# A change to a kernel

A Trainium2 kernel in raw Bass. Each change is traced through the code before it is run; then its result is given, and at the end why.

## The inputs

From the reference program:

~~~python
D_MODEL = 1024
BATCH = 1
SEQ = 512
DEPTH = 1
CHUNK = 64
MIX_WIDTH = D_MODEL
POOL_WIDTH = D_MODEL // 2
POOL_GROUPS = 4
POOL_GROUP_DIM = POOL_WIDTH // POOL_GROUPS
POOL_WINDOWS = (2, 4, 8, 16)
GDN_WIDTH = MIX_WIDTH - POOL_WIDTH
GDN_HEADS = 4
GDN_HEAD_DIM = GDN_WIDTH // GDN_HEADS
CONV_WIDTH = 4
D_FF = 4 * D_MODEL
EPS = 1e-6
IN_WIDTH = POOL_WIDTH + 4 * GDN_WIDTH + 2 * GDN_HEADS
DEPTH_2 = 2
N_MIXERS = 2
NEG_INF = -1e30
FORCE_SCORE = 1e9
N_HEADS = 16
HEAD_DIM = 64
N_KV_GROUPS = 4
HEADS_PER_GROUP = N_HEADS // N_KV_GROUPS
ATTN_WIDTH = N_HEADS * HEAD_DIM
KV_WIDTH = N_KV_GROUPS * HEAD_DIM
CMP_BLOCK = 32
CMP_STRIDE = 16
CMP_HIDDEN = 256
SEL_BLOCK = 64
SEL_TOPK = 16
WINDOW = 512
Q_BLOCK = 64
NSA_IN = ATTN_WIDTH + 6 * KV_WIDTH + 3 * N_HEADS + ATTN_WIDTH
SSM_WIDTH = D_MODEL
SSM_GROUP = 16
SSM_GROUPS = SSM_WIDTH // SSM_GROUP
SSM_STATE = 64
SCAN_CHUNK = 128
DT_MIN = 1e-3
DT_MAX = 1e-1
_drawn_inputs = setup_inputs
def setup_inputs(seed=0):
    out = dict(first_inputs(seed))
    for name, value in second_inputs(seed + 1).items():
        if name != "x":
            out[name + "_2"] = value
    return out
def setup_inputs(seed=0):
    import zlib
    import numpy as np
    out = dict(_drawn_inputs(seed))
    spreads = {}
    factors = {'norm_mix': 3.092,
     'gdn_norm': 7.112,
     'norm_mlp': 3.416,
     'l0_norm_2': 7.109,
     'l0_cmp_k_pe_2': 8.0,
     'l0_cmp_v_pe_2': 34.094,
     'l1_norm_2': 27.38,
     'l1_log_dt_2': 83.176,
     'l1_lambda_re_2': 200.0,
     'l1_lambda_im_2': 70.744,
     'l1_b_re_2': 139.92,
     'l1_b_im_2': 133.24,
     'l1_c_re_2': 130.688,
     'l1_c_im_2': 111.784,
     'final_norm_2': 23.804}
    for name, (base, spread) in spreads.items():
        noise = np.random.default_rng([zlib.crc32(name.encode()), seed]).standard_normal(out[name].shape)
        drawn = base * np.exp(spread * noise) if base else spread * noise
        out[name] = __import__('jax').numpy.asarray(drawn.astype(out[name].dtype))
    for name, factor in factors.items():
        out[name] = (out[name] * factor).astype(out[name].dtype)
    return out
~~~

## The kernel

This version passes the check below. Parts that the changes do not touch are left out, as marked.

~~~python
import numpy as np
import concourse.bass as bass
from concourse import mybir
from contextlib import ExitStack
STOP = 99
D = 1024
T = 512
KT = D // 128
TT = T // 128
EPS = 1e-6
NEG = -1e30
NHG = 4
CH = 64
NCH = T // CH
FT = 4 * D // 128
PAD = 16
PW = T + PAD
# ... lines 18 to 22 left out
NCMP = (T - CMPB) // CMPS + 1
# ... lines 24 to 28 left out
NPAIR = SG // 2
SLOTS = dict(inp=20, out=8, up0=16, down0=16, up1=16, down1=16, nsa=16, val=4, zed=8, nout=8, sin=16, glu=16, sout=8)
TILES = dict(inp=20, out=8, up0=16, down0=8, up1=16, down1=8, nsa=16, val=4, zed=8, nout=8, sin=16, glu=16, sout=8)
def bases(counts):
    at, out = 0, {}
# ... lines 34 to 37 left out
SLOT0, NSLOT = bases(SLOTS)
# ... lines 39 to 51 left out
def build(nc, A, scratch, out_dram):
# ... lines 53 to 58 left out
    with ctx:
        def sb(name, shape):
            return ctx.enter_context(nc.sbuf_tensor(name, shape, f32))
        def sem(name):
            return ctx.enter_context(nc.semaphore(name))
        f32r = mybir.dt.float32r
        plan = [nc.sbuf_base + -nc.sbuf_base % 64]
        def place(name, shape, dtype=f32, over=None, at=0):
            size = 4 * int(np.prod(shape[1:]))
            if over is None:
                start = plan[0]
                plan[0] += size + -size % 64
            else:
                start = PLACE[over] + at
            PLACE[name] = start
            return nc.alloc_sbuf_tensor_at(name, shape, dtype, offset=start)
        PLACE = {}
        KB = 1024
        hT = place("hT", [128, KT, T])
        uT = place("uT", [128, KT, T])
        mixT = place("mixT", [128, KT, T])
        uH = place("uH", [128, KT, T], f32r, over="uT")
        uL = place("uL", [128, KT, T], f32r, over="mixT")
        RING_FF = 4
        RING = 4
        raw = place("raw", [128, RING, 512])
        wh = place("wh", [128, RING, 512], f32r)
        wl = place("wl", [128, RING, 512], f32r)
        bigA = place("bigA", [128, 16704])
        bigB = place("bigB", [128, 16384])
# ... lines 89 to 100 stand in the diff
            return consts[:, a:a + CONST_W[name]]
        def param(name):
            a = PARAM_AT[name]
            return params[:, a:a + PARAM_W[name]]
        def view(t, at, *dims):
            n = int(np.prod(dims))
            v = t[:, at:at + n]
            if len(dims) == 2:
                return v.rearrange("p (a b) -> p a b", b=dims[1])
            if len(dims) == 3:
                return v.rearrange("p (a b c) -> p a b c", b=dims[1], c=dims[2])
            return v
        uflat = uT[:, :, :].rearrange("p a b -> p (a b)")
        ident, ones = const("ident"), const("ones")
        projT = view(bigA, 0, 20, PW)
        qkvT = view(bigA, 20 * PW, 12, T)
        GA = TT * NHG * 128
        arr = [view(bigB, i * GA, TT, NHG * 128) for i in range(8)]
        brr = [view(bigA, 4 * PW + i * GA, TT, NHG * 128) for i in range(3)]
        urr = [view(uflat, i * GA, TT, NHG * 128) for i in range(2)]
        dec, kd, kbe, vb, Mm, aiT, Aa, Xx = arr
        A2, A2T, A4 = brr
        A4T, Rr = urr
        kcT, val, AT, A8, Yy, Bm32, Bm64, aS = kbe, vb, Xx, Aa, A2, A2T, A4, A2
        gB = Mm
        abS = small[:, 0:32].rearrange("p (t c) -> p t c", c=8)
        w_ab = small[:, 32:96]
        gx, ga, ge, gl, gg, bta, gc, eg, ekd, beg = (small[:, 96 + 16 * i:112 + 16 * i] for i in range(10))
        nalog = small[:, 256:272]
        egl = small[:, 272:304]
# ... lines 131 to 137 stand in the diff
        pooled = view(bigB, 4096, 4, T)
        eps_ap, one_ap, zero_ap = small[:, 304:305], small[:, 305:306], small[:, 307:308]
        nsT = view(bigA, 0, 16, T)
        zsT = view(bigA, 8192, KT, T)
        vtok = view(bigA, 12288, TT, 512)
        relu, squared = view(bigB, 8192, 4, T), view(bigB, 10240, 4, T)
        swapped = view(bigB, 8192, 4, T)
        blk = [view(bigB, 10240 + 1984 * i, NG, CMPB // 2, NCMP) for i in range(2)]
        kcmp = view(bigA, 16320, 2, NCMP)
        vcmp = bigA[0:NCMP, 16384:16384 + NG * DH]
        w1 = [bigB[:, 0:4096], bigB[:, 4096:8192]]
        w2 = [bigB[:, 14208:14336], bigB[:, 14336:14464]]
        w_gate = bigB[:, 14464:14848]
        hid = [view(bigB, 14848 + 248 * i, 2, NG, NCMP) for i in range(2)]
# ... lines 152 to 161 left out
        UNITS = [(t, half, qt) for t in range(KT) for half in range(2) for qt in range(TT)]
# ... lines 163 to 166 left out
        yF = view(bigB, 8192, KT, T)
        yD = view(bigB, 12288, KT, T)
        ptab = ([view(bigA, 12288 + 288 * i, 9, NPAIR) for i in range(2)]
                + [view(consts, CONST_AT["dist"] + 288 * i, 9, NPAIR) for i in range(2)])
        pk = [bigA[:, 13440 + 32 * i:13472 + 32 * i] for i in range(16)]
        BWT = [view(bigB, 4096 * i, NPAIR, 128) for i in range(2)]
        Tm = view(bigB, 4096, SG // 2, 128)
        Kl = bigB[0:SC, 0:4096].rearrange("p (g c) -> p g c", c=128)
        Eri = [view(bigB, 8192 + 2048 * i, NPAIR, NC8) for i in range(2)]
        tmpS = [bigB[:, 12288 + 1024 * i:13312 + 1024 * i] for i in range(2)]
        rho = view(bigB, 12288, NPAIR, NC8)
        rot = [bigB[:, 2048 * i:2048 * i + 2048] for i in range(2)]
        bc = [view(bigB, 14336 + 512 * i, NPAIR, SC) for i in range(4)]
        CA = [view(uflat, 0, NPAIR, 128), view(mixT[:, :, :].rearrange("p a b -> p (a b)"), 0, NPAIR, 128)]
        mag = view(bigA, 13952, 9, NPAIR)
# ... lines 182 to 193 stand in the diff
        cs_sub = sem("cmp_max_subtracted")
        cs_mm, cs_x, cs_exp, cs_p, cs_t, cs_ev = (sem(f"cmp_{n}") for n in
                                                  ("scores", "shifted", "exp", "probs", "transposed", "probsT"))
        ds_ready = sem("slopes_ready")
        at_qk, at_s, at_m, at_e, at_p, at_t, at_ev, at_v, at_o = (sem(f"att_{n}") for n in
# ... lines 199 to 208 left out
        t_zero, t_in = sem("lag_matrix_zero"), sem("lag_matrix_filled")
        y_mm, y_ev, y_stored, y_in, y_d, y_act, y_g = (sem(f"y_{n}") for n in (
            "product", "evicted", "stored", "regrouped", "skip", "gelu", "split"))
        glu_s, glu_m, glu_lead, glu_o = sem("glu_sigmoid"), sem("glu_gated"), sem("glu_lead"), sem("glu_out")
        y_lead = sem("y_lead")
# ... lines 214 to 220 stand in the diff
        half_used = sem("half_used")
        x_full, x_lead = sem("x_full"), sem("x_lead")
        tile_evicted = sem("tile_evicted")
        rms_sq, rms_sum, rms_std, rms_out = sem("rms_squares"), sem("rms_sum"), sem("rms_std"), sem("rms_out")
        dvc = sem("dve_chain")
        acc_ = sem("act_chain")
        pads0 = sem("pads_zero")
        ab_ready, ab_copied = sem("ab_ready"), sem("ab_copied")
        pooled_done, pool_mm, pool_out = sem("pooled"), sem("pool_product"), sem("pool_out")
        conv_step, conv_silu = sem("conv_step"), sem("conv_silu")
        l2_sq, l2_sum, l2_std, l2_out = sem("l2_squares"), sem("l2_sum"), sem("l2_std"), sem("l2_out")
        gate_a, gate_b = sem("gate_scalar_engine"), sem("gate_vector_engine")
        gate_mm = sem("gate_cumsum")
        row_mm, row_dec, row_exp, dec_exp = sem("row_sums"), sem("row_masked"), sem("row_exp"), sem("decay_ready")
        qd_done = sem("q_decayed")
# ... lines 236 to 244 stand in the diff
        ROUNDS = ["attn", "attnT", "ktok", "vtok", "gram", "AT", "A2", "A2T", "R2", "A4", "A4T", "R4",
                  "A8", "R8", "X32", "Y32", "R32", "X64", "Y64", "R64", "val", "kcT"]
        def hd(x, tt, h):
            return x[:, tt, h * 128:(h + 1) * 128]
        @block.sync
        def _(sp):
            for j in range(RING):
                sp.dma_start(raw[:, j, :], A["wstream"][j]).then_inc(half_loaded[j], 16)
            with sp.Fori(1, LIM // RING) as m:
                for j in range(RING):
                    sp.wait_ge(half_split, m * RING + j - RING + 1)
                    sp.dma_start(raw[:, j, :], A["wstream"][m * RING + j]).then_inc(half_loaded[j], 16)
            if STOP < 99:
                for q in (s_wab, s_wpool, s_param, s_const):
                    sp.wait_ge(q, 16)
        @block.tensor
        def _(pe):
            u_parts = (uH, uL)
# ... lines 263 to 267 left out
            def product(out, left, right, first, last):
                (lh, ll), (rh, rl) = left, right
                pe.matmul(out, lh, rh, start=first, stop=False)
                pe.matmul(out, lh, rl, start=False, stop=False)
                return pe.matmul(out, ll, rh, start=False, stop=last)
            def half_slot(out, n, j, right, first, last, ready=None):
                pe.wait_ge(half_split, n + 1)
                for k in range(4):
                    if ready is not None:
                        pe.wait_ge(ready[0], ready[1] + k + 1)
# ... lines 278 to 280 left out
            def tile_group(name, m, x, first=False, ready=None):
                for t in range(4):
                    if not first:
                        pe.wait_ge(tile_evicted, m * 4 + TILE0[name] + t - 3)
                    for h in range(2):
                        half_slot(ps[:, t, :], m * 8 + 2 * SLOT0[name] + 2 * t + h, (2 * t + h) % RING,
                                  lambda k: (x[0][:, h * 4 + k, :], x[1][:, h * 4 + k, :]), h == 0, h == 1,
                                  (ready[0], ready[1] + 4 * h) if ready is not None and t == 0 else None)
            def linear(name, x=(uH, uL), first=False, ready=None):
                tile_group(name, 0, x, first=first, ready=ready)
                with pe.Fori(1, TILES[name] // 4) as m:
                    tile_group(name, m, x)
            pe.wait_ge(s_const, 16)
            rms_pe(0)
# ... lines 295 to 306 stand in the diff
                pe.wait_ge(pooled_done, g + 1)
                pe.wait_ge(tile_evicted, TILES["inp"])
                pe.matmul(ps[:, g, :], w_pool[:, g, :], pooled[:, g, :], start=True, stop=True).then_inc(pool_mm, 1)
            for i in range(8):
                pe.wait_ge(l2_sq, i + 1)
                if i < 1:
# ... lines 313 to 319 stand in the diff
            pe.matmul(ps[:, 0, 16:32], const("block"), gg, start=True, stop=True)
            for c in range(2):
                i = pe.matmul(ps[:, 0, 32 + 16 * c:48 + 16 * c], const("half")[:, 128 * c:128 * c + 128], gg,
                              start=True, stop=True)
            i.then_inc(gate_mm, 1)
            for tt in range(TT):
# ... lines 326 to 328 left out
                for h in range(NHG):
# ... lines 330 to 332 left out
            if STOP <= 2:
# ... lines 334 to 364 left out
            for r, name in enumerate(ROUNDS):
                for tt in range(TT):
                    if r:
                        pe.wait_ge(rnd_ev, 4 * (r - 1) + tt + 1)
                    for h in range(NHG):
# ... lines 370 to 376 left out
            if STOP <= 3:
                return
            pe.wait_ge(rnd_ev, 4 * len(ROUNDS))
            pe.wait_ge(qd_done, TT)
            for c in range(NCH):
# ... lines 382 to 397 stand in the diff
                    o = ps[:, 5 + 2 * half, h * CH:(h + 1) * CH]
                    pe.matmul(o, S[:, h * 128:(h + 1) * 128], qkvT[:, h, c * CH:(c + 1) * CH], start=True, stop=False)
                    i = pe.matmul(o, vnew[P, h * 128:(h + 1) * 128],
                                  aiT[P, tt, h * 128 + 64 * half:h * 128 + 64 * half + 64], start=False, stop=True)
# ... lines 402 to 411 stand in the diff
                pe.wait_ge(ff_room, RING_FF + FT // 2 * (part + 1))
                with pe.Fori(0, 2) as m:
                    for t in range(4):
                        pe.wait_ge(tile_evicted, m * 4 + TILE0[f"down{part}"] + t - 3)
                        for h in range(4):
                            half_slot(ps[:, t, :], m * 16 + 2 * SLOT0[f"down{part}"] + 4 * t + h, h,
# ... lines 418 to 420 left out
            if STOP <= 4:
                return
            linear("nsa", ready=(rms_out, 3 * KT))
            pe.wait_ge(tile_evicted, TILE0["val"])
            for k in range(KT):
                pe.wait_ge(half_split, 2 * SLOT0["val"] + k + 1)
                for tt in range(TT):
                    tok = slice(tt * 128, (tt + 1) * 128)
# ... lines 429 to 440 stand in the diff
            pe.wait_ge(s_w1, 32)
            for x in range(2):
                pe.wait_ge(blk_done, x + 1)
                for ht in range(2):
                    for l in range(CMPB // 2):
# ... lines 446 to 451 left out
            for half in range(2):
                for ht in range(2):
                    i = pe.matmul(ps[64 * half:64 * half + 64, 7, 0:2 * NCMP], w2[0][:, ht * 64:(ht + 1) * 64],
# ... lines 455 to 464 left out
            for tt in range(TT):
                if tt >= 2:
                    pe.wait_ge(cs_x, tt - 1)
                for t in range(KT):
                    for half in range(2):
                        P = slice(64 * half, 64 * half + 64)
# ... lines 471 to 483 left out
            def scores(u):
                t, half, qt = UNITS[u]
                P = slice(64 * half, 64 * half + 64)
# ... lines 487 to 493 left out
            def turn(u):
                t, half, qt = UNITS[u]
# ... lines 496 to 502 left out
            def values(u):
                t, half, qt = UNITS[u]
# ... lines 505 to 550 left out
            def lag_kernel(m):
                if m >= 2:
                    pe.wait_ge(k_ev, m - 1)
                for q in range(4):
                    for half in range(2):
                        pair = m * 4 + q
                        P = slice(64 * half, 64 * half + 64)
# ... lines 558 to 565 left out
            def chunk_outputs(m):
                if m >= 2:
                    pe.wait_ge(y_ev, m - 1)
                for q in range(8):
                    for half in range(2):
                        pair = m * 8 + q
                        g = 2 * pair + half
                        P = slice(64 * half, 64 * half + 64)
# ... lines 574 to 601 left out
        def _(act):
# ... lines 603 to 610 left out
            act.dma_start(w_ab, A["w_ab"]).then_inc(s_wab, 16)
            act.dma_start(bigB[:, 0:512], A["w_pool"]).then_inc(s_wpool, 16)
            def rms_act(n):
                for k in range(KT):
                    act.activation(uT[:, k, :], hT[:, k, :], ACT.Square).then_inc(rms_sq, 1)
                act.wait_ge(rms_sum, n + 1)
                act.activation(rms[:, :], ps[:, 4, :], ACT.Sqrt, scale=1.0 / D, bias=eps_ap).then_inc(rms_std, 1)
            full = [0]
            def lead(dst):
                n = full[0]
                full[0] += 1
                act.wait_ge(x_full, n + 1)
                act.activation(dst, xs[:, n % 2, :], ACT.Copy).then_inc(x_lead, 1)
            act.wait_ge(s_x, 16)
            act.wait_ge(pads0, 3)
            rms_act(0)
            for k in range(KT):
                lead(uH[:, k, :])
            def evict(name, lo, hi, f):
                with act.Fori(lo // 4, hi // 4) as m:
# ... lines 631 to 651 stand in the diff
                    act.wait_ge(l2_out, i - 1)
                act.activation(l2n[:, i % 2, :], ps[:, 4 + i % 2, :], ACT.Sqrt, bias=eps_ap).then_inc(l2_std, 1)
            act.wait_ge(gate_b, 1)
            own(act.activation(ge, ga, ACT.Exp, scale=-1.0))
            act.activation(gl, ge, ACT.Ln, bias=one_ap).then_inc(gate_a, 1)
# ... lines 657 to 660 left out
            act.activation(egl, ps[:, 0, 32:64], ACT.Exp).then_inc(gate_a, 1)
            act.activation(ekd, gl, ACT.Exp).then_inc(gate_a, 1)
            for tt in range(TT):
                act.wait_ge(row_dec, tt + 1)
                for h in range(NHG):
                    i = act.activation(hd(dec, tt, h), hd(dec, tt, h), ACT.Exp, bias=gc[:, tt * 4 + h:tt * 4 + h + 1])
                i.then_inc(dec_exp, 1)
# ... lines 668 to 673 stand in the diff
                act.wait_ge(sc_o, c + 1)
                src = ps[:, 5 + 2 * (c % 2), 0:NHG * CH].rearrange("p (h c) -> p h c", c=CH)
                act.activation(gdnO[:, :, c * CH:(c + 1) * CH], src, ACT.Copy).then_inc(sc_oe, 1)
            act.wait_ge(sc_oe, NCH)
            sq = urr[1].rearrange("p a b -> p (a b)")
            for h in range(NHG):
# ... lines 680 to 688 stand in the diff
                act.dma_start(w1[x], A[f"cmp_{n}_w1"]).then_inc(s_w1, 16)
                act.dma_start(w2[x], A[f"cmp_{n}_w2"]).then_inc(s_w2, 16)
            act.dma_start(w_gate, A["w_gate"]).then_inc(s_wgate, 16)
            for k in range(KT):
                lead(uH[:, k, :])
            for part in range(2):
                name = f"up{part}"
                if part:
                    act.wait_ge(tile_evicted, TILE0[name])
                with act.Fori(0, FT // 8) as m:
                    for j in range(4):
                        act.wait_ge(half_used, m * 8 + 2 * SLOT0[name] + 2 * j + 2)
                        act.activation(relu[:, j, :], ps[:, j, :], ACT.Relu).then_inc(tile_evicted, 1)
                        act.wait_ge(tile_evicted, m * 4 + TILE0[name] + j + 1)
                        act.wait_ge(ff_room, m * 4 + part * FT // 2 + j + 1)
                        act.activation(squared[:, j, :], relu[:, j, :], ACT.Square).then_inc(ff_sq, 1)
                        act.wait_ge(ff_sq, m * 4 + part * FT // 2 + j + 1)
                        act.activation(ffH[:, m * 4 + j, :], squared[:, j, :], ACT.Copy).then_inc(ff_lead, 1)
# ... lines 707 to 716 left out
            act.wait_ge(half_used, 2 * SLOT0["val"] + KT)
            for tt in range(TT):
                act.activation(vtok[:, tt, :], ps[:, tt, :], ACT.Copy).then_inc(tile_evicted, 1)
            act.wait_ge(g_mm, 1)
            act.activation(small[:, 308:500], ps[:, 5, 0:192], ACT.Sigmoid).then_inc(g_out, 1)
            act.wait_ge(tile_evicted, TILE0["nsa"] + 16)
# ... lines 723 to 736 left out
            for n in range(16):
                act.wait_ge(cs_t, n + 1)
                tt, b = n // 4, n % 4
                act.activation(pcT[:, b * 4:b * 4 + 4, tt * 128:(tt + 1) * 128],
                               ps[0:NCMP, 4 + n % 2, :].rearrange("p (h q) -> p h q", q=128), ACT.Copy).then_inc(cs_ev, 1)
            for n in range(len(UNITS) + 2):
                if n < len(UNITS):
                    t, half, qt = UNITS[n]
                    W = (qt + 1) * 128
                    act.wait_ge(at_m, n + 1)
                    for b in range(2):
                        i = act.activation(prob[:, n % 3, b, 0:W], prob[:, n % 3, b, 0:W], ACT.Exp,
                                           bias=anmax[:, n % 3, b:b + 1], accum_out=asum[:, n % 3, b:b + 1])
                    i.then_inc(at_e, 1)
                if n >= 2:
# ... lines 752 to 756 left out
                    act.activation(probT[:, u % 3, :, 0:W], ps[:, 4:6, 0:W], ACT.Copy).then_inc(at_ev, 1)
# ... lines 758 to 770 left out
            act.activation(pk[7], pk[5], ACT.Sin, scale=0.5).then_inc(ssm_a, 1)
            act.wait_ge(tile_evicted, TILE0["nout"] + 8)
# ... lines 773 to 775 left out
            def store_b(c):
                for ri in range(2):
                    for q in range(2):
                        act.wait_ge(bt_mm, c * 4 + ri * 2 + q + 1)
                        act.activation(BWT[ri].rearrange("p g c -> p (g c)")[:, (c * 8 + q * 4) * 128:(c * 8 + q * 4 + 4) * 128],
                                       ps[:, 4 + q, :], ACT.Copy).then_inc(bt_ev, 1)
# ... lines 782 to 796 left out
            for n in range(8):
                q, ri = n // 2, n % 2
                act.wait_ge(w_mm, n + 1)
                act.activation(wri[ri].rearrange("p g c -> p (g c)")[:, q * 512:(q + 1) * 512], ps[:, 4 + n % 2, :], ACT.Copy).then_inc(w_ev, 1)
            act.wait_ge(rot_in, 1)
            def store_kernel(m):
                act.wait_ge(k_mm, m + 1)
                n = m % 4
                act.activation(Kl[:, n * 8:n * 8 + 8, :].rearrange("p (q h) c -> p h q c", h=2),
                               ps[0:SC, m % 2 * 2:m % 2 * 2 + 2, :].rearrange("p h (q c) -> p h q c", c=128),
                               ACT.Copy).then_inc(k_ev, 1)
            def fill_lags(part):
                act.wait_ge(k_ev, (part + 1) * 4)
                for j in range(FR):
                    act.dma_start(Tm[112 - 16 * j:128 - 16 * j, :, 16 * j:128], Kl[:, :, 0:128 - 16 * j]).then_inc(t_in, 16)
            def store_y(part):
                for m in range(2 * part, 2 * part + 2):
                    act.wait_ge(y_mm, m + 1)
                    act.activation(uc[:, m * 16:m * 16 + 16, :].rearrange("p (q h) c -> p h q c", h=2),
                                   ps[:, 4 + m % 2 * 2:6 + m % 2 * 2, :].rearrange("p h (q c) -> p h q c", c=NC8),
                                   ACT.Copy).then_inc(y_ev, 1)
                act.wait_ge(y_ev, 2 * part + 2)
                act.dma_start(scratch["y"][part], uc[:, part * 32:part * 32 + 32, :]).then_inc(y_stored, 16)
            def load_y(part):
                act.wait_ge(y_stored, 16 * part + 16)
# ... lines 822 to 826 left out
            def gelu(part):
                for k in range(4 * part, 4 * part + 4):
# ... lines 829 to 831 left out
                    act.activation(uH[:, k, :], yD[:, k, :], ACT.Copy).then_inc(y_lead, 1)
# ... lines 833 to 848 left out
            with act.Fori(0, 4) as m:
                for x in range(2):
                    act.wait_ge(half_used, m * 8 + 2 * SLOT0["glu"] + 4 * x + 4)
                    act.wait_ge(tile_evicted, m * 4 + TILE0["glu"] + 2 * x - 2)
                    act.activation(sg[:, x, :], ps[:, 2 * x + 1, :], ACT.Sigmoid).then_inc(glu_s, 1)
                for x in range(2):
                    act.wait_ge(glu_m, m * 2 + x + 1)
                    act.activation(mH[:, m * 2 + x, :], gprod[:, x, :], ACT.Copy).then_inc(glu_lead, 1)
# ... lines 857 to 862 left out
        def _(pool):
            def split_weights(lo, hi):
                hi = min(hi, LIM)
                if hi <= lo:
                    return
                with pool.Fori(lo // RING, hi // RING) as m:
                    for j in range(RING):
                        pool.wait_ge(half_loaded[j], m * 16 + 16)
                        if lo:
                            pool.wait_ge(half_used, m * RING + j - RING + 1)
                        pool.tensor_tensor(wh[:, j, :], raw[:, j, :], zero_ap.to_broadcast([128, 512]), ALU.add).then_inc(half_lead, 1)
                        pool.wait_ge(half_lead, m * RING + j + 1)
                        pool.tensor_tensor(wl[:, j, :], raw[:, j, :], wh[:, j, :].bitcast(f32), ALU.subtract).then_inc(half_split, 1)
            pool.memset(projT[:, :, 0:PAD], 0.0).then_inc(pads0, 1)
            pool.memset(eps_ap, EPS).then_inc(pads0, 1)
# ... lines 878 to 886 stand in the diff
            for n in range(NH):
                t, half = n // 2, n % 2
                if n >= 2:
                    pool.wait_ge(at_s, 4 * (n - 1))
                pool.tensor_scalar(dsl[:, n % 2, :], const("dist"), const("slope")[:, half * 8 + t:half * 8 + t + 1], 0.0,
                                   ALU.mult, ALU.add).then_inc(ds_ready, 1)
            split_weights(2 * SLOT0["nout"] + RING, 2 * SLOT0["glu"])
            pool.wait_ge(tables, 1)
            pool.wait_ge(half_used, 2 * SLOT0["glu"])
            for c in range(4):
                gs = slice(16 + c * 4, 20 + c * 4)
# ... lines 898 to 912 left out
        def _(dve):
# ... lines 914 to 919 left out
            def rest(dst, leading):
                n = split[0]
                split[0] += 1
                dve.wait_ge(x_lead, n + 1)
                return dve.tensor_tensor(dst, xs[:, n % 2, :], leading.bitcast(f32), ALU.subtract)
            def rms_dve(n, weight, dst):
                dve.wait_ge(rms_std, n + 1)
                own(dve.reciprocal(rms[:, :], rms[:, :]))
                for k in range(KT + 1):
                    if k < KT:
                        if dst is None:
# ... lines 931 to 934 left out
                            i.then_inc(x_full, 1)
# ... lines 936 to 939 left out
                    if k and dst is None:
                        rest(uL[:, k - 1, :], uH[:, k - 1, :]).then_inc(rms_out, 1)
            def residual(name):
                with dve.Fori(0, 2) as m:
                    for j in range(4):
                        per = 2 * SLOTS[name] // TILES[name]
                        dve.wait_ge(half_used, (m * 4 + j + 1) * per + 2 * SLOT0[name])
                        dve.tensor_tensor(hT[:, m * 4 + j, :], hT[:, m * 4 + j, :], ps[:, j, :], ALU.add).then_inc(tile_evicted, 1)
# ... lines 948 to 967 left out
            with dve.Fori(0, 12) as n:
# ... lines 969 to 971 left out
                dve.tensor_scalar(y, projT[:, n + 4, PAD - 3:PW - 3], cw[:, bass.ds(n * CONV, 1)], None, ALU.mult).then_inc(conv_step, 1)
                for i in range(1, CONV):
                    dve.wait_ge(conv_step, n * 4 + i)
                    dve.scalar_tensor_tensor(y, projT[:, n + 4, PAD - 3 + i:PW - 3 + i], cw[:, bass.ds(n * CONV + i, 1)], y,
                                             ALU.mult, ALU.add).then_inc(conv_step, 1)
            dve.wait_ge(ab_ready, 1)
# ... lines 978 to 997 left out
            dve.tensor_tensor(gl, ps[:, 0, 16:32], gc, ALU.subtract).then_inc(gate_b, 1)
# ... lines 999 to 1001 left out
            for tt in range(TT):
                dve.wait_ge(row_mm, tt + 1)
                dve.scalar_tensor_tensor(dec[:, tt, :].rearrange("p (h c) -> p h c", c=128),
                                         ps[:, 4 + tt, :].rearrange("p (h c) -> p h c", c=128), -1.0, mneg,
                                         ALU.mult, ALU.add).then_inc(row_dec, 1)
# ... lines 1007 to 1014 left out
            for r, name in enumerate(ROUNDS):
                for tt in range(TT):
# ... lines 1017 to 1051 left out
                    elif name == "A8":
                        dve.tensor_copy(A8[:, tt, :], p)
                        i = masked(Bm64, tt, "low64")
                    else:
                        dst = {"A2": A2, "A2T": A2T, "A4": A4, "X32": Xx, "X64": Xx, "Y32": Yy, "Y64": Yy,
                               "val": val, "kcT": kcT}[name]
                        i = dve.tensor_copy(dst[:, tt, :], p)
                    i.then_inc(rnd_ev, 1)
                if name == "attn":
                    dve.wait_ge(row_exp, TT)
                    for tt in range(TT):
                        q = qkvT[:, 0:4, tt * 128:(tt + 1) * 128]
# ... lines 1064 to 1100 stand in the diff
            for part in range(2):
                with dve.Fori(0, FT // 8) as m:
                    for j in range(4):
                        dve.wait_ge(ff_lead, m * 4 + part * FT // 2 + j + 1)
                        dve.tensor_tensor(ffL[:, m * 4 + j, :], squared[:, j, :], ffH[:, m * 4 + j, :].bitcast(f32),
                                          ALU.subtract).then_inc(ff_room, 1)
                residual(f"down{part}")
            rms_dve(2, "norm_final", hT)
            rms_dve(3, "l0_norm", None)
            if STOP <= 4:
                return
            dve.wait_ge(swapped_in, 8 * 16)
            for x, name in enumerate(("kpe", "vpe")):
                for g in range(NG):
                    for par in range(2):
                        P = slice(64 * par, 64 * par + 64)
# ... lines 1117 to 1131 left out
            for tt in range(TT):
                cols = slice(tt * NCMP, (tt + 1) * NCMP)
# ... lines 1134 to 1136 left out
                dve.tensor_tensor(two, two, ps[:, tt % 2 * 2:tt % 2 * 2 + 2, 0:8 * NCMP], ALU.add).then_inc(cs_x, 1)
                dve.wait_ge(cs_x, tt + 1)
                own(dve.tensor_reduce(cm, pc[tt], AX.X, ALU.max))
                dve.tensor_tensor(pc[tt], pc[tt], wide(cm), ALU.subtract).then_inc(cs_sub, 1)
            for tt in range(TT):
                cols = slice(tt * NCMP, (tt + 1) * NCMP)
# ... lines 1143 to 1149 left out
            def shift(u):
                t, half, qt = UNITS[u]
# ... lines 1152 to 1164 left out
            def weigh(u):
                t, half, qt = UNITS[u]
# ... lines 1167 to 1173 left out
            def finish(t):
# ... lines 1175 to 1177 left out
                dve.tensor_tensor(xs[:, t % 2, :], ps[:, 6 + t % 2, :], zsT[:, t, :], ALU.mult).then_inc(x_full, 1)
            def finish_rest(t):
                rest(uL[:, t, :], uH[:, t, :]).then_inc(at_o, 1)
# ... lines 1181 to 1289 left out
            dve.wait_ge(half_used, 2 * SLOT0["sin"] + 32)
            for c in range(2):
# ... lines 1292 to 1301 left out
                dve.tensor_tensor(o[1], tv[0], tv[1], ALU.subtract).then_inc(ca_done, 1)
# ... lines 1303 to 1314 left out
            dve.tensor_tensor(wf[1], wf[1], rot[0], ALU.subtract).then_inc(rot_in, 1)
# ... lines 1316 to 1323 left out
            dve.tensor_tensor(wf[1], wf[1], Ef[1], ALU.add).then_inc(x_done, 1)
            for part in range(2):
                dve.wait_ge(y_in, (part + 1) * 32 * 16)
                if part:
                    dve.wait_ge(k_mm, 8)
                for k in range(4 * part, 4 * part + 4):
# ... lines 1330 to 1332 left out
                    dve.scalar_tensor_tensor(o, u_, param("d_skip")[:, k:k + 1], y_, ALU.mult, ALU.add).then_inc(y_d, 1)
                for k in range(4 * part, 4 * part + 4):
                    dve.wait_ge(y_lead, k + 1)
                    dve.tensor_tensor(uL[:, k, :], yD[:, k, :], uH[:, k, :].bitcast(f32), ALU.subtract).then_inc(y_g, 1)
            with dve.Fori(0, 4) as m:
                for x in range(2):
                    dve.wait_ge(glu_s, m * 2 + x + 1)
                    dve.tensor_tensor(gprod[:, x, :], ps[:, 2 * x, :], sg[:, x, :], ALU.mult).then_inc(tile_evicted, 2)
                    dve.wait_ge(tile_evicted, m * 4 + TILE0["glu"] + 2 * x + 2)
                    dve.tensor_tensor(gprod[:, x, :], gprod[:, x, :], szT[:, m * 2 + x, :], ALU.mult).then_inc(glu_m, 1)
                for x in range(2):
                    dve.wait_ge(glu_lead, m * 2 + x + 1)
                    dve.tensor_tensor(mL[:, m * 2 + x, :], gprod[:, x, :], mH[:, m * 2 + x, :].bitcast(f32),
                                      ALU.subtract).then_inc(glu_o, 1)
# ... lines 1347 to 1349 left out
def constants():
# ... lines 1351 to 1366 left out
    tok = p[:, :, None] + 128 * np.arange(TT)[None, :, None]
# ... lines 1368 to 1381 left out
def lay_out(i):
    a = {}
    w_in = i["w_in"][0]
    nsa = i["l0_w_in_2"]
# ... lines 1386 to 1392 left out
    val = v_both.reshape(4, 2, 128, 512).transpose(0, 2, 1, 3).reshape(4, 128, 1024)
# ... lines 1394 to 1410 left out
    pair = lambda v: v.reshape(NPAIR, 128, -1).transpose(1, 0, 2).reshape(128, -1)
# ... lines 1412 to 1443 left out
~~~

## The check

Each version is built for the chip and then run in the instruction-level simulator with its race detector on. The run must end, and the outputs must be finite and agree with the reference within bounds. A version can fail by a data race, a semaphore race, a deadlock, NaN or inf, wrong values, a read of memory that it has not written, or a refusal by the build. The simulator fills memory that was never written with NaN and refuses most reads of bytes that still belong to an earlier tile.

## Change 1, to the kernel above

~~~diff
--- before.py
+++ after.py
@@ -89,12 +89,14 @@
         ffH = place("ffH", [128, FT // 2, T], f32r, over="bigA")
         ffL = place("ffL", [128, FT // 2, T], f32r, over="bigA", at=32 * KB)
         mH = place("mH", [128, KT, T], f32r, over="bigB")
-        mL = place("mL", [128, KT, T], f32r, over="bigB", at=16 * KB)
+        mL = place("mL", [128, KT, T], f32r, over="bigB", at=32 * KB)
         consts = place("const_table", [128, NCONST])
         params = place("param_table", [128, NPARAM])
         rms = place("rms", [128, T])
         xs = place("xs", [128, 2, T])
         small = place("small", [128, 704])
+        wabH, wabL = place("wabH", [128, 64], f32r), place("wabL", [128, 64], f32r)
+        wgH, wgL = (place(n, [128, 384], f32r, over="bigB", at=4 * (15360 + 384 * i)) for i, n in enumerate(("wgH", "wgL")))
         ps = ctx.enter_context(nc.psum_tensor("ps", [128, 8, 512], f32))
         def const(name):
             a = CONST_AT[name]
@@ -131,7 +133,7 @@
         Sst = view(mixT[:, :, :].rearrange("p a b -> p (a b)"), 4 * T, 2, 512)
         vnew = mixT[:, 6, :]
         l2n = mixT[:, 4:6, :]
-        sqb = urr
+        sq_qk = view(bigB, 12288, 8, T)
         gdnO = view(uflat, 0, NHG, T)
         w_pool = view(bigB, 0, 4, 128)
         ptmp = [bigB[:, 1024:1024 + PW], bigB[:, 2048:2048 + PW]]
@@ -182,12 +184,12 @@
         mag8 = small[:, 308:340]
         rK = [small[:, 340 + 32 * i:372 + 32 * i] for i in range(6)]
         baS = [bigA[:, 14240 + 1024 * i:15264 + 1024 * i] for i in range(2)]
-        sg = view(bigB, 8192, 2, T)
-        gprod = view(bigB, 9216, 2, T)
+        sg = view(bigB, 4096, 2, T)
+        gprod = view(bigB, 5120, 2, T)
         s_w1 = sem("cmp_w1_loaded")
         swapped_in = sem("halves_swapped")
         s_w2 = sem("cmp_w2_loaded")
-        s_wgate = sem("w_gate_loaded")
+        s_wgate, wgate_split = sem("w_gate_loaded"), sem("w_gate_split")
         g_mm, g_out = sem("gate_product"), sem("gates_ready")
         blk_done, cmp_h, cmp_act, cmp_mm, cmp_out = (sem(f"compress_{n}") for n in
                                                      ("windows", "hidden", "silu", "product", "ready"))
@@ -214,7 +216,7 @@
         s_x = sem("x_loaded")
         s_const = sem("consts_loaded")
         s_param = sem("params_loaded")
-        s_wab = sem("w_ab_loaded")
+        s_wab, wab_split = sem("w_ab_loaded"), sem("w_ab_split")
         s_wpool = sem("w_pool_loaded")
         half_loaded = [sem(f"half{j}_loaded") for j in range(RING)]
         half_lead, half_split = sem("half_lead"), sem("half_split")
@@ -236,9 +238,9 @@
         rnd_mm, rnd_ev = sem("round_product"), sem("round_evicted")
         sc_k, sc_v, sc_u, sc_s, sc_o, sc_oe = (sem(f"scan_{n}") for n in
                                               ("k_state", "v_new", "update", "state", "out", "out_copied"))
-        go_sq, go_sum, go_std, go_out = sem("gdn_squares"), sem("gdn_sum"), sem("gdn_std"), sem("gdn_out")
+        go_sq, go_sum, go_std = sem("gdn_squares"), sem("gdn_sum"), sem("gdn_std")
         ff_sq, ff_lead, ff_room = sem("ff_squared"), sem("ff_lead"), sem("ff_places_freed")
-        m_split = sem("mixed_split")
+        m_lead, m_split = sem("mixed_lead"), sem("mixed_split")
         out_done = sem("out_written")
         LIM = {1: 40, 2: 40, 3: 40, 4: 184, 5: 256}.get(STOP, 2 * NSLOT)
         block = ctx.enter_context(nc.Block())
@@ -295,12 +297,12 @@
             linear("inp", first=True, ready=(rms_out, 0))
             if STOP <= 1:
                 return
-            pe.wait_ge(s_wab, 16)
+            pe.wait_ge(wab_split, 2)
             for tt in range(TT):
                 for k in range(KT):
-                    for part in range(2):
-                        i = pe.matmul(ps[:, 5, tt * 8:(tt + 1) * 8], u_parts[part][:, k, tt * 128:(tt + 1) * 128].bitcast(f32),
-                                      w_ab[:, k * 8:(k + 1) * 8], start=k == 0 and part == 0, stop=k == KT - 1 and part == 1)
+                    tok = slice(tt * 128, (tt + 1) * 128)
+                    i = product(ps[:, 5, tt * 8:(tt + 1) * 8], (uH[:, k, tok], uL[:, k, tok]),
+                                (wabH[:, k * 8:(k + 1) * 8], wabL[:, k * 8:(k + 1) * 8]), k == 0, k == KT - 1)
             i.then_inc(ab_ready, 1)
             pe.wait_ge(s_wpool, 16)
             for g in range(4):
@@ -313,7 +315,7 @@
                     pe.wait_ge(ab_copied, 1)
                 if i >= 2:
                     pe.wait_ge(l2_std, i - 1)
-                pe.matmul(ps[:, 4 + i % 2, :], ones, uT[:, i, :], start=True, stop=True).then_inc(l2_sum, 1)
+                pe.matmul(ps[:, 4 + i % 2, :], ones, sq_qk[:, i, :], start=True, stop=True).then_inc(l2_sum, 1)
             pe.wait_ge(gate_b, 2)
             pe.wait_ge(pool_out, 4)
             pe.matmul(ps[:, 0, 0:16], const("cumsum"), gg, start=True, stop=True)
@@ -382,16 +384,18 @@
                 tt, half = c // 2, c % 2
                 P = slice(64 * half, 64 * half + 64)
                 S = Sst[:, c % 2, :]
-                pe.wait_ge(sc_s, c + 1)
-                for h in range(NHG):
-                    i = pe.matmul(ps[P, 4, h * 128:(h + 1) * 128], kcT[:, tt, h * 128 + 64 * half:h * 128 + 64 * half + 64],
-                                  S[:, h * 128:(h + 1) * 128], start=True, stop=True)
-                i.then_inc(sc_k, 1)
-                pe.wait_ge(sc_v, c + 1)
-                for h in range(NHG):
-                    i = pe.matmul(ps[:, 6, h * 128:(h + 1) * 128], kd[P, tt, h * 128:(h + 1) * 128],
-                                  vnew[P, h * 128:(h + 1) * 128], start=True, stop=True)
-                i.then_inc(sc_u, 1)
+                for pair in range(2):
+                    pe.wait_ge(sc_s, 2 * c + pair + 1)
+                    for h in (2 * pair, 2 * pair + 1):
+                        i = pe.matmul(ps[P, pair, h * 128:(h + 1) * 128], kcT[:, tt, h * 128 + 64 * half:h * 128 + 64 * half + 64],
+                                      S[:, h * 128:(h + 1) * 128], start=True, stop=True)
+                    i.then_inc(sc_k, 1)
+                for pair in range(2):
+                    pe.wait_ge(sc_v, 2 * c + pair + 1)
+                    for h in (2 * pair, 2 * pair + 1):
+                        i = pe.matmul(ps[:, 2 + pair, h * 128:(h + 1) * 128], kd[P, tt, h * 128:(h + 1) * 128],
+                                      vnew[P, h * 128:(h + 1) * 128], start=True, stop=True)
+                    i.then_inc(sc_u, 1)
                 if c >= 2:
                     pe.wait_ge(sc_oe, c - 1)
                 for h in range(NHG):
@@ -402,10 +406,10 @@
                 i.then_inc(sc_o, 1)
             for h in range(NHG):
                 pe.wait_ge(go_sq, h + 1)
-                pe.matmul(ps[:, h, :], ones, urr[1].rearrange("p a b -> p (a b)")[:, h * T:(h + 1) * T],
+                pe.matmul(ps[:, 4 + h, :], ones, urr[1].rearrange("p a b -> p (a b)")[:, h * T:(h + 1) * T],
                           start=True, stop=True).then_inc(go_sum, 1)
-            pe.wait_ge(m_split, KT)
-            linear("out", x=(mH, mL))
+            pe.wait_ge(sc_s, 2 * (NCH + 1))
+            linear("out", x=(mH, mL), ready=(m_split, 0))
             rms_pe(1)
             for part in range(2):
                 linear(f"up{part}", ready=(rms_out, KT) if part == 0 else None)
@@ -429,12 +433,12 @@
                     i = product(ps[:, tt, :], (uH[:, k, tok], uL[:, k, tok]), (wh[:, k % RING, :], wl[:, k % RING, :]),
                                 k == 0, k == KT - 1)
                 i.then_inc(half_used, 1)
-            pe.wait_ge(s_wgate, 16)
+            pe.wait_ge(wgate_split, 2)
             for tt in range(TT):
                 for k in range(KT):
-                    for part in range(2):
-                        i = pe.matmul(ps[:, 5, tt * 48:(tt + 1) * 48], u_parts[part][:, k, tt * 128:(tt + 1) * 128].bitcast(f32),
-                                      w_gate[:, k * 48:(k + 1) * 48], start=k == 0 and part == 0, stop=k == KT - 1 and part == 1)
+                    tok = slice(tt * 128, (tt + 1) * 128)
+                    i = product(ps[:, 5, tt * 48:(tt + 1) * 48], (uH[:, k, tok], uL[:, k, tok]),
+                                (wgH[:, k * 48:(k + 1) * 48], wgL[:, k * 48:(k + 1) * 48]), k == 0, k == KT - 1)
             i.then_inc(g_mm, 1)
             linear("zed")
             pe.wait_ge(g_out, 1)
@@ -631,21 +635,22 @@
                     for j in range(4):
                         act.wait_ge(half_used, m * 8 + 2 * SLOT0[name] + 2 * j + 2)
                         f(m * 4 + j, ps[:, j, :]).then_inc(tile_evicted, 1)
-            evict("inp", 0, 16, lambda n, p: act.activation(projT[:, n, PAD:PW], p, ACT.Copy))
+            def silu_convolved(lo):
+                with act.Fori(lo, lo + 4) as n:
+                    act.wait_ge(conv_step, n * 4 + 4)
+                    act.activation(qkvT[:, n, :], qkvT[:, n, :], ACT.Silu).then_inc(conv_silu, 1)
+                    if lo < 8:
+                        act.wait_ge(conv_silu, n + 1)
+                        act.activation(sq_qk[:, n, :], qkvT[:, n, :], ACT.Square).then_inc(l2_sq, 1)
+            evict("inp", 0, 12, lambda n, p: act.activation(projT[:, n, PAD:PW], p, ACT.Copy))
+            silu_convolved(0)
+            evict("inp", 12, 16, lambda n, p: act.activation(projT[:, n, PAD:PW], p, ACT.Copy))
+            silu_convolved(4)
             evict("inp", 16, 20, lambda n, p: act.activation(projT[:, n, PAD:PW], p, ACT.Silu))
-            if STOP <= 1:
-                return
-            with act.Fori(0, 12) as n:
-                act.wait_ge(conv_step, n * 4 + 4)
-                act.activation(qkvT[:, n, :], qkvT[:, n, :], ACT.Silu).then_inc(conv_silu, 1)
+            silu_convolved(8)
             for g in range(4):
                 act.wait_ge(pool_mm, g + 1)
                 act.activation(mixT[:, g, :], ps[:, g, :], ACT.Copy, scale=param("pool_scale")[:, g:g + 1]).then_inc(pool_out, 1)
-            act.wait_ge(conv_silu, 8)
-            act.wait_ge(ab_ready, 1)
-            act.wait_ge(conv_silu, 12)
-            for i in range(8):
-                act.activation(uT[:, i, :], qkvT[:, i, :], ACT.Square).then_inc(l2_sq, 1)
             for i in range(8):
                 act.wait_ge(l2_sum, i + 1)
                 if i >= 2:
@@ -668,6 +673,10 @@
             for tt in range(TT):
                 act.wait_ge(row_mm, tt + 1)
                 act.activation(A4T[:, tt, :], ps[:, 4 + tt, :], ACT.Exp).then_inc(row_exp, 1)
+            act.wait_ge(rnd_ev, 4 * (ROUNDS.index("gram") + 1))
+            act.wait_ge(pool_out, 4)
+            for g in range(4):
+                act.activation(mH[:, g, :], mixT[:, g, :], ACT.Copy).then_inc(m_lead, 1)
             if STOP <= 3:
                 return
             for c in range(NCH):
@@ -680,9 +689,9 @@
                 act.activation(sq[:, h * T:(h + 1) * T], gdnO[:, h, :], ACT.Square).then_inc(go_sq, 1)
             for h in range(NHG):
                 act.wait_ge(go_sum, h + 1)
-                act.activation(qkvT[:, h, :], ps[:, h, :], ACT.Sqrt, scale=1.0 / 128, bias=eps_ap).then_inc(go_std, 1)
-            for k in range(KT):
-                lead(mH[:, k, :])
+                act.activation(qkvT[:, h, :], ps[:, 4 + h, :], ACT.Sqrt, scale=1.0 / 128, bias=eps_ap).then_inc(go_std, 1)
+            for h in range(NHG):
+                lead(mH[:, 4 + h, :])
             act.wait_ge(tile_evicted, TILE0["out"] + 8)
             rms_act(1)
             for x, n in enumerate("kv"):
@@ -878,9 +887,23 @@
             pool.memset(one_ap, 1.0).then_inc(pads0, 1)
             pool.memset(zero_ap, 0.0).then_inc(pads0, 1)
             pool.wait_ge(pads0, 4)
+            def split_small(loaded, done, w, parts):
+                pool.wait_ge(loaded, 16)
+                pool.tensor_copy(parts[0][:, :], w).then_inc(done, 1)
+                pool.wait_ge(done, 1)
+                pool.tensor_tensor(parts[1][:, :], w, parts[0][:, :].bitcast(f32), ALU.subtract).then_inc(done, 1)
             split_weights(0, RING)
-            split_weights(RING, 2 * 20)
-            split_weights(2 * 20, 2 * SLOT0["nout"] + RING)
+            split_weights(RING, 2 * 12)
+            split_small(s_wab, wab_split, w_ab, (wabH, wabL))
+            split_weights(2 * 12, 2 * SLOT0["out"] + RING)
+            for g in range(4):
+                pool.wait_ge(m_lead, g + 1)
+                if g == 0:
+                    pool.wait_ge(rnd_ev, 4 * (ROUNDS.index("A8") + 1))
+                pool.tensor_tensor(mL[:, g, :], mixT[:, g, :], mH[:, g, :].bitcast(f32), ALU.subtract).then_inc(m_split, 1)
+            split_weights(2 * SLOT0["out"] + RING, 2 * SLOT0["nsa"])
+            split_small(s_wgate, wgate_split, w_gate, (wgH, wgL))
+            split_weights(2 * SLOT0["nsa"], 2 * SLOT0["nout"] + RING)
             if STOP <= 4:
                 return
             pool.wait_ge(cmp_act, 2)
@@ -1064,37 +1087,39 @@
                         dve.tensor_tensor(q, q, A4T[:, tt, :].rearrange("p (h c) -> p h c", c=128), ALU.mult).then_inc(qd_done, 1)
             if STOP <= 3:
                 return
-            dve.memset(Sst[:, 0, :], 0.0).then_inc(sc_s, 1)
+            dve.memset(Sst[:, 0, :], 0.0).then_inc(sc_s, 2)
             for c in range(NCH):
                 tt, half = c // 2, c % 2
                 P = slice(64 * half, 64 * half + 64)
-                dve.wait_ge(sc_k, c + 1)
-                if c >= 2:
-                    dve.wait_ge(sc_o, c - 1)
-                dve.tensor_tensor(vnew[P, :], val[P, tt, :], ps[P, 4, :], ALU.subtract).then_inc(sc_v, 1)
-                dve.wait_ge(sc_u, c + 1)
-                if c >= 1:
-                    dve.wait_ge(sc_o, c)
-                for h in range(NHG):
-                    i = dve.scalar_tensor_tensor(Sst[:, (c + 1) % 2, h * 128:(h + 1) * 128], Sst[:, c % 2, h * 128:(h + 1) * 128],
-                                                 egl[:, half * 16 + tt * 4 + h:half * 16 + tt * 4 + h + 1],
-                                                 ps[:, 6, h * 128:(h + 1) * 128], ALU.mult, ALU.add)
-                i.then_inc(sc_s, 1)
-            dve.wait_ge(sc_s, NCH + 1)
+                for pair in range(2):
+                    cols = slice(256 * pair, 256 * pair + 256)
+                    dve.wait_ge(sc_k, 2 * c + pair + 1)
+                    if c >= 2 and pair == 0:
+                        dve.wait_ge(sc_o, c - 1)
+                    dve.tensor_tensor(vnew[P, cols], val[P, tt, cols], ps[P, pair, cols], ALU.subtract).then_inc(sc_v, 1)
+                for pair in range(2):
+                    dve.wait_ge(sc_u, 2 * c + pair + 1)
+                    if c >= 1 and pair == 0:
+                        dve.wait_ge(sc_o, c)
+                    for h in (2 * pair, 2 * pair + 1):
+                        i = dve.scalar_tensor_tensor(Sst[:, (c + 1) % 2, h * 128:(h + 1) * 128], Sst[:, c % 2, h * 128:(h + 1) * 128],
+                                                     egl[:, half * 16 + tt * 4 + h:half * 16 + tt * 4 + h + 1],
+                                                     ps[:, 2 + pair, h * 128:(h + 1) * 128], ALU.mult, ALU.add)
+                    i.then_inc(sc_s, 1)
+            dve.wait_ge(sc_s, 2 * (NCH + 1))
             dve.wait_ge(sc_o, NCH)
             for h in range(NHG):
                 dve.wait_ge(go_std, h + 1)
                 own(dve.reciprocal(qkvT[:, h, :], qkvT[:, h, :]))
                 own(dve.scalar_tensor_tensor(gdnO[:, h, :], gdnO[:, h, :], param("gdn_norm"), qkvT[:, h, :], ALU.mult, ALU.mult))
-                dve.tensor_tensor(mixT[:, 4 + h, :], gdnO[:, h, :], projT[:, 16 + h, PAD:PW], ALU.mult).then_inc(go_out, 1)
-            dve.wait_ge(go_out, NHG)
-            for k in range(KT + 1):
-                if k < KT:
-                    if k >= 2:
-                        dve.wait_ge(m_split, k - 1)
-                    dve.tensor_copy(xs[:, k % 2, :], mixT[:, k, :]).then_inc(x_full, 1)
-                if k:
-                    rest(mL[:, k - 1, :], mH[:, k - 1, :]).then_inc(m_split, 1)
+                if h >= 2:
+                    dve.wait_ge(m_split, 4 + h - 1)
+                dve.tensor_tensor(xs[:, h % 2, :], gdnO[:, h, :], projT[:, 16 + h, PAD:PW], ALU.mult).then_inc(x_full, 1)
+                if h >= 1:
+                    if h == 1:
+                        dve.wait_ge(m_split, 4)
+                    rest(mL[:, 3 + h, :], mH[:, 3 + h, :]).then_inc(m_split, 1)
+            rest(mL[:, 7, :], mH[:, 7, :]).then_inc(m_split, 1)
             residual("out")
             rms_dve(1, "norm_mlp", None)
             dve.memset(small[:, 306:307], 0.0).then_inc(ff_room, RING_FF)
~~~

### Trace

1. The hunks in order.
 - Placement: `mL` moves from bigB byte 16 KB to 32 KB. `wabH/wabL` are new (256 B each); `wgH/wgL` sit in bigB at words 15360 and 15744.
 - Views: `sq_qk` takes bigB words 12288..16383. `sg/gprod` move to bigB 4096 and 5120.
 - Semaphores: `wgate_split`, `wab_split` and `m_lead` are new; `go_out` goes.
 - PE: the ab and gate products use f32r pairs, l2 reads `sq_qk`, and the scan splits by head pair over banks 0..3. The gdn sums move to banks 4..7, and `out` waits on `m_split`.
 - ACT: silu and squares interleave with evictions, and `mH[:, 0:4]` is written early.
 - Pool: two small splits, plus `mL[:, 0:4]`.
 - DVE: the scan goes by pair, and the tail writes `xs` directly.

2. Placement in words. Each `arr` entry is 2048 words: dec 0, kd 2048, kbe 4096, vb 6144, Mm 8192, aiT 10240, Aa 12288, Xx 14336. So `mH` is dec plus kd, and `mL` (8192..12287) is Mm plus aiT. Growth is 512 bytes per partition; the constant-table widths are left out, so no total can be formed.

3. Is dec still live when ACT writes `mH[:, g]`? ACT waits `rnd_ev >= 4 * (4 + 1) = 20`, after the gram eviction. The names that use a decay mask are attn and gram, and printed later rounds copy or mask other buffers. The exact eviction lines are left out. The source `mixT[:, g, :]` is covered by `act.wait_ge(pool_out, 4)`.

4. Is Mm live when Pool writes `mL[:, g]`? Pool waits `m_lead` g+1 and `rnd_ev >= 4 * 13 = 52`, the end of A8. The A8 branch ends with `i = masked(Bm64, tt, "low64")`, and that instruction carries the increment. The source inside `masked` is unprinted; if it is Mm, 52 covers it. Later printed destinations are Xx, Yy, val and kcT, none of them Mm.

5. Can ACT deadlock in the interleaving? `silu_convolved(0)` needs `conv_step` 4, 8, 12, 16, for n = 0..3, which read `projT` tiles 4..7. `evict("inp", 0, 12)` has supplied 12 tiles. `silu_convolved(4)` reads tiles 8..11, with 16 evicted; the last group reads tiles 12..15, with 20 evicted. PE tile 12 needs `tile_evicted` 9, already met. DVE's wait at lines 969 to 971 is left out; with a per-tile wait there is no cycle.

6. Removed ACT waits: `conv_silu` 8, `ab_ready` 1, `conv_silu` 12. The ab wait protected `uT` from the squares, which now go to `sq_qk`. The remaining early writes in the uT area, such as `A4T`, follow `row_mm`, later on PE than the ab product. The Trainium skill's TensorE page has matmuls complete in program order. Each square waits `conv_silu >= n + 1`. The v silu results precede `pool_out` on ACT's strict FIFO, and PE waits `pool_out` 4 before the gate products that lead to the rounds. `sq_qk` lies over Aa and Xx, whereas w_pool, ptmp and pooled end at word 6144, so nothing printed is live there.

7. ab split. Pool waits `s_wab` 16, copies, waits `done` 1, subtracts; PE waits 2. Only Pool increments. The cut at half 24 is divisible by 4. PE needs these operands only after all 40 input halves, and Pool reaches them after 24, so there is no cycle. Does `pool.tensor_copy` into f32r round as the add of zero does elsewhere? No printed line settles it. If it kept all bits, `wabL` would be zero and accuracy would lean on the matmul's rounding; this is a small risk.

8. Scan, c = 0: the memset gives `sc_s` 2; pairs need 1 and 2. DVE waits `sc_k` 1 and 2, gives `sc_v` 1 and 2; PE gives `sc_u` 1 and 2; DVE lifts `sc_s` to 3 and 4. At c = 1 PE needs 3 and 4. At c = 4 it needs 9 and 10, supplied by c = 3 as 2+8 = 10. At c = 7 the total reaches 18 = 2 * (NCH + 1), as waited.

9. Does PE hit a bank DVE reads? PE writes bank 1 while DVE reads bank 0; it writes bank 2 after `sc_v` while DVE may read 1; it writes 3 while DVE reads 2. Outputs use 5 and 7. Bank 2 is rewritten at c+1 only after both `sc_s` values of c, so DVE has finished reading it. Every group starts and stops alone, so cleared bits harm nothing.

10. Reuse of `vnew` and `Sst`. The pair-0 waits `sc_o >= c - 1` and `sc_o >= c` stand before pair 1 on the same DVE queue, so they cover both. State reads of `Sst[c % 2]` on DVE follow `sc_k` 2c+2, which requires the previous `sc_s` increments, closing that read after write.

11. Gdn sums use banks 4..7. Outputs in 5 and 7 were copied before `act.wait_ge(sc_oe, NCH)`, ahead of the squares PE waits on. `out` then uses banks 0..3 after `pe.wait_ge(sc_s, 18)`, so DVE's scan reads are over.

12. Tail. Leads and rests number 8 before it, so n = 8 + h has slot h % 2, matching `xs[:, h % 2, :]`. At h = 1 DVE waits `m_split` 4, all Pool's, then the rest of h = 0 makes 5. h = 2 waits 5; h = 3 waits 6, made at h = 2. The last rest makes 8. Can mixed increments meet a PE wait of 1..4? DVE cannot increment below 4, so Pool alone meets those; 5..8 are DVE's alone. Total n becomes 12, even, so the next norm keeps slot parity. The kd and aiT bytes are free because DVE passed `sc_o` NCH before the first `x_full`.

13. Pool order: it splits up to half 44, which needs `half_used` 40, available after `inp`. Only then does it make `m_split` 1..4. PE's `out` needs half 40 and `m_split` 1, both available. Later splits to 184 need PE progress, which holds. All bounds (24, 44, 184, 244) divide by 4.

14. Gate split: `hid` ends at 14848 + 496 = 15344, below 15360; `wgL` ends at 16128. The DMA into `w_gate` is queued before the up phase, so Pool's wait on `s_wgate` resolves. Xx is dead by then. PE reads after `wgate_split` 2. Views at lines 152 to 161 are left out.

15. GLU: `mL` now covers yF, read by DVE before the y split that feeds the product. `sg/gprod` cover 4096..6143 in Tm, whose PE reads precede the GLU matmuls that `half_used` signals. `mH` (0..4095) and `mL` (8192..12287) miss both.

16. Weighing: no fault follows from printed lines. The riskiest new access is `mL[:, 0:4]` over Mm during the rounds, held by the `rnd_ev` 52 wait; next come the unseen DVE tile wait and the Pool copy's rounding. The forecast is a pass.

Verdict before the run: it passes the check (chance of passing: 77 in 100).

### Result

The version passed the check.

## Why change 1 passed

A near version failed with a data race:

~~~text
PsumBankConflict: PSUM bank conflict (core 0): PE WRITE(ps) and the earlier DVE READ(ps) both use PSUM bank 2, partitions 0-31, and nothing orders them: the earlier instruction is DVE instruction #324 and engine PE is only synchronized with DVE instructions through #322.
[cut]
~~~

From that version to this one:

~~~diff
--- before.py
+++ after.py
@@ -407,6 +407,7 @@
             for h in range(NHG):
                 pe.wait_ge(go_sq, h + 1)
-                pe.matmul(ps[:, h, :], ones, urr[1].rearrange("p a b -> p (a b)")[:, h * T:(h + 1) * T],
+                pe.matmul(ps[:, 4 + h, :], ones, urr[1].rearrange("p a b -> p (a b)")[:, h * T:(h + 1) * T],
                           start=True, stop=True).then_inc(go_sum, 1)
+            pe.wait_ge(sc_s, 2 * (NCH + 1))
             linear("out", x=(mH, mL), ready=(m_split, 0))
             rms_pe(1)
@@ -689,5 +690,5 @@
             for h in range(NHG):
                 act.wait_ge(go_sum, h + 1)
-                act.activation(qkvT[:, h, :], ps[:, h, :], ACT.Sqrt, scale=1.0 / 128, bias=eps_ap).then_inc(go_std, 1)
+                act.activation(qkvT[:, h, :], ps[:, 4 + h, :], ACT.Sqrt, scale=1.0 / 128, bias=eps_ap).then_inc(go_std, 1)
             for h in range(NHG):
                 lead(mH[:, 4 + h, :])
~~~

The tightest place is the end of the scan. In the last chunk, c = 7, DVE's `scalar_tensor_tensor` reads `ps[:, 2 + pair, ...]`, banks 2 and 3, after `sc_u`. Before the sums, PE's newest wait on DVE is `sc_v` 16, which precedes those reads. `go_sq` comes from ACT, which waits `sc_o`, raised by PE's outputs, and its own `sc_oe`, so it says nothing of DVE's state updates of c = 7.

The near version wrote the sums with `ps[:, h, :]`. Its message has PE writing bank 2 while DVE #324's read is pending, with PE synchronized through #322. In the printed code the only PE write to bank 2 left unordered after such a read is the h = 2 sum, so the read is a c = 7 pair-0 update and #322 fits the last `vnew` subtract. Here the sums and ACT's Sqrt use `ps[:, 4 + h, :]`, away from banks 2 and 3. `pe.wait_ge(sc_s, 2 * (NCH + 1))`, which is 18, then orders all DVE's scan reads before `out` reuses banks 0 to 3.

The rule comes from the message and the Trainium skill's PSUM page: two engines on one bank and quadrant need an ordering. The move alone, without the wait, is not run.

The trace in hindsight. Step 11 decided it: sums in 4 to 7, then `out` after 18. It did not say that the sums themselves would run beside DVE's reads of banks 2 and 3, nor name earlier users of banks 4 and 6. Steps 3, 4, 5 and 14 rested on left-out lines (eviction sources, `masked`, the DVE tile wait, hidden views); step 7 left the copy's rounding open. The pass settles these for the simulator: no race, no deadlock, values within bounds. It does not show how a Pool copy into f32r rounds on the chip.

To carry over. When matmuls are moved or a scan is split over new PSUM banks, list for each bank the last access by each other engine and check that PE has waited on a semaphore raised after that access; a wait on a third engine helps only if that engine, itself or through other engines, had waited for that access before its signal.
